# A change to a kernel

A Trainium2 kernel in raw Bass. Each change is traced through the code before it is run; then its result is given, and at the end why.

## The inputs

From the reference program:

~~~python
D_MODEL = 1024
BATCH = 1
SEQ = 256
DEPTH = 2
CTX_LEN = 256
GRID_W = 64
N_MOD = 6
RMS_EPS = 1e-6
NEG_INF = -1e30
D_POOL = D_MODEL // 2
POOL_WINDOWS = (2, 4, 8, 16)
D_POOL_GROUP = D_POOL // len(POOL_WINDOWS)
NA_HEAD_DIM = 64
D_NA = D_MODEL - D_POOL
NA_HEADS = D_NA // NA_HEAD_DIM
WIN_R = 8
WIN_C = 16
D_IN_EVEN = D_POOL + 3 * D_NA
RW_HEAD = 64
RW_HEADS = D_MODEL // RW_HEAD
DECAY_LORA = 64
AAA_LORA = 64
GATE_LORA = 128
GN_EPS = 64e-5
D_FF = 4 * D_MODEL
HEAD_DIM = 64
ROPE_DIM = HEAD_DIM // 4
ROPE_THETA = 500000.0
NORM_EPS = 1e-6
NEG_INF_2 = -1e30
FORCE_SCORE = 1e6
MOBA_HEADS = D_MODEL // (2 * HEAD_DIM)
MOBA_BLOCK = 256
MOBA_TOPK = 3
MOBA_QCHUNK = 32
DIFF_HEADS = D_MODEL // (4 * HEAD_DIM)
DIFF_VDIM = 2 * HEAD_DIM
DIFF_QCHUNK = 128
MOBA_W = MOBA_HEADS * HEAD_DIM
DIFF_QK_W = DIFF_HEADS * 2 * HEAD_DIM
DIFF_V_W = DIFF_HEADS * DIFF_VDIM
EVEN_IN = 3 * MOBA_W + 2 * DIFF_QK_W + DIFF_V_W
EVEN_MIX = MOBA_W + DIFF_V_W
NSA_GROUP = 4
CMP_BLOCK = 32
def setup_inputs(seed=0):
    out = dict(first_inputs(seed))
    for name, value in second_inputs(seed + 1).items():
        if name != "x":
            out[name + "_2"] = value
    return out
def setup_inputs(seed=0):
    import zlib
    import numpy as np
    out = dict(_drawn_inputs(seed))
    spreads = {}
    factors = {'ev_rpb': 8.0,
     'rw_w1': 8.0,
     'rw_w2': 8.0,
     'rw_a0': 3.521,
     'rw_a1': 4.479,
     'rw_a2': 4.112,
     'rw_kk': 3.099,
     'rw_lnb': 8.0,
     'norm1_g_2': 8.0,
     'norm2_g_2': 4.039,
     'final_g_2': 2.894,
     'ev_lambda_2': 8.0,
     'ev_subln_g_2': 8.0,
     'od_cmp_pos_2': 6.59,
     'od_cmp_b1_2': 8.0,
     'od_cmp_b2_2': 8.0,
     'moe_bg_2': 8.0,
     'moe_be_2': 8.0}
    for name, (base, spread) in spreads.items():
        noise = np.random.default_rng([zlib.crc32(name.encode()), seed]).standard_normal(out[name].shape)
        drawn = base * np.exp(spread * noise) if base else spread * noise
        out[name] = jnp.asarray(drawn.astype(out[name].dtype))
    for name, factor in factors.items():
        out[name] = (out[name] * factor).astype(out[name].dtype)
    return out
~~~

## The kernel

This version passes the check below. Parts that the changes do not touch are left out, as marked.

~~~python
import numpy as np
import concourse.bass as bass
from concourse import mybir
from contextlib import ExitStack
FP32 = mybir.dt.float32
FP32R = mybir.dt.float32r
INT32 = mybir.dt.int32
ALU = mybir.AluOpType
ACT = mybir.ActivationFunctionType
AX = mybir.AxisListType
P = 128
D = 1024
KT = D // P
SEQ = 256
CTX, X = 0, 1
HD = 64
# ... lines 17 to 24 left out
N_CMP = (SEQ - 32) // 16 + 1
# ... lines 26 to 34 left out
for _n, _w in (("ident", 128), ("ones", 128), ("block_ones", 128), ("swap", 128), ("cos", 256), ("sin", 256),
               ("causal", 128), ("cmp_mask", 2 * N_CMP), ("cmp_live", 2),
               ("order", 2 * 128), ("first_level", 2 * 64), ("later_levels", 2 * 5 * 64), ("ident64", 64),
               ("scan_keep", 512), ("tie", 4), ("eps", 2), ("heads", 30)):
    _const(_n, _w)
N_CONST = sum(w for _, w in CONST_COLS.values())
def constants():
    c = {}
    i = np.arange(P)
    c["ident"] = np.eye(P)
    c["ones"] = np.ones((P, P))
    c["block_ones"] = (i[:, None] // HD == i[None, :] // HD).astype(np.float64)
# ... lines 47 to 50 left out
    for p in range(P):
        d = p % HD
# ... lines 53 to 75 left out
    c["eps"] = np.broadcast_to(np.array([RMS_EPS, GN_EPS]), (P, 2))
    c["heads"] = (np.arange(30)[None, :] == 14 + i[:, None] // HD)
# ... lines 78 to 123 left out
def weight_blocks(a):
# ... lines 125 to 131 left out
    def quarters(w):
        return [b for q in range(4) for b in cols(np.asarray(w)[q * D:(q + 1) * D])]
    def halves(w):
        return list(np.asarray(w).reshape(2, KT, P, 256).transpose(0, 2, 1, 3).reshape(2, P, SLOT))
    def wide(w):
        return [np.asarray(w).reshape(2, P, D).transpose(1, 0, 2).reshape(P, SLOT)]
# ... lines 138 to 155 left out
    taken = dict.fromkeys(g, 0)
# ... lines 157 to 183 left out
def small_weights(a):
    tall = lambda w: np.asarray(w).reshape(KT, P, P).transpose(1, 0, 2).reshape(P, D)
    pair = lambda w: tall(np.concatenate([np.asarray(w)[0, 0], np.asarray(w)[0, 1]], 1))
    stack = lambda w: np.asarray(w)[0].reshape(P, D)
# ... lines 188 to 205 left out
    row, col = t // GRID_W, t % GRID_W
# ... lines 207 to 216 left out
        self.at = {}
# ... lines 218 to 223 left out
        self.own = (None, 0)
        self.counter = None
        self.at_block = 0
        self.taken = {}
# ... lines 228 to 231 left out
    def step(self, *event, by=1, sem=None):
        s = sem or self.counter
        self.count[s] = self.count.get(s, 0) + by
        self.own = (s, self.count[s])
        if event:
            self.mark(*event)
        return self.semaphore(s), by
    def mark(self, *event):
        assert event not in self.events.at, event
        self.events.at[event] = self.own
    def wait_ge(self, name, value):
        if name is not None and self.reached.get(name, 0) < value:
            self.reached[name] = value
            self.eng.wait_ge(self.semaphore(name), value)
def bass_two_blocks(nc, weights, consts, params, small, bias, pool_inv, x_t, out_t, events):
    ctx = ExitStack()
    with ctx:
# ... lines 249 to 253 left out
        def after(*event):
            if not events.known:
                return None, 0
            return events.known[event]
# ... lines 258 to 265 left out
        ps = ctx.enter_context(nc.psum_tensor("banks", [P, 8, 512], FP32))
        def cn(name, a=0, w=None, rows=slice(0, P)):
            at, width = CONST_COLS[name]
            return CN[rows, at + a:at + (a + w if w else width)]
        def pr(name, a=0, w=None, rows=slice(0, P)):
            at, width = PARAM_COLS[name]
            return PR[rows, at + a:at + (a + w if w else width)]
        def area(at, *dims):
            n = int(np.prod(dims))
            assert at + n <= ARENA, (at, dims)
            v = arena[:, at:at + n]
            if len(dims) == 1:
                return v
            names = "abcd"[:len(dims)]
            return v.rearrange(f"p ({' '.join(names)}) -> p {' '.join(names)}", **dict(zip(names, dims)))
        def psum(bank, a=0, w=512, rows=slice(0, P)):
            return ps[rows, bank, a:a + w]
# ... lines 283 to 335 left out
        def slot(j, k, width, a=0, w=None, rows=slice(0, P)):
            at = (j % N_SLOTS) * SLOT + k * width + a
            return ring[rows, at:at + (w or width)]
        bank_state = {"next": 0, "holder": [None] * 8, "open": list(range(7))}
        def take_bank(pe, key, banks=None):
            pool = banks or bank_state["open"]
            b = pool[bank_state["next"] % len(pool)]
            bank_state["next"] += 1
            if bank_state["holder"][b] is not None:
                pe.wait_ge(*after("taken", *bank_state["holder"][b]))
            bank_state["holder"][b] = key
            events.where[key] = b
            return b
        def bank_of(key):
            return events.where_known.get(key, 0)
# ... lines 351 to 371 left out
        class Splits:
# ... lines 373 to 416 left out
            def tokens(self, pe, j, key):
                b = take_bank(pe, key)
                for tt_ in range(2):
                    t = slice(tt_ * P, (tt_ + 1) * P)
# ... lines 421 to 514 left out
        def mod_vectors(v, m, chunks=range(6)):
# ... lines 516 to 518 left out
            M = MOD[m]
# ... lines 520 to 528 left out
            for chunk in chunks:
                vecs = mod_vecs(m, 4 * chunk)
                t, s = slice(chunk * KT, (chunk + 1) * KT), slice(vecs[0], vecs[-1] + 1)
                b = bias_at[:, t].unsqueeze(2).to_broadcast([P, KT, len(vecs)])
# ... lines 533 to 535 left out
            for chunk in chunks:
                if chunk in gains:
# ... lines 538 to 540 left out
                    nc.vector.scalar_tensor_tensor(part, part, plus, g.unsqueeze(2).to_broadcast([P, KT, len(vecs)]),
# ... lines 542 to 549 left out
        def load_table(act, fn):
            act.wait_ge(*after("consts"))
            act.wait_ge(*act.own)
            nc.scalar.activation(TOUCH[:, 0:1], cn("eps", 0, 1), fn).then_inc(*act.step())
        def rms_scalar(act, key, src, segs, inputs, meanwhile=None):
# ... lines 555 to 562 left out
            load_table(act, ACT.Sqrt)
            act.wait_ge(*after("sums", key))
            nc.scalar.activation(RS[:, segs[0]:segs[-1] + 1, :],
                                 psum(bank_of(("sums", key)), 0, w).rearrange("p (s t) -> p s t", t=SEQ),
                                 ACT.Sqrt, bias=cn("eps", 0, 1), scale=1.0 / D).then_inc(*act.step("taken", "sums", key))
# ... lines 568 to 635 left out
        def root_scalar(act, key, seg, at=0):
            act.wait_ge(*after("sums", key, seg))
            nc.scalar.activation(RS[:, seg, :], psum(bank_of(("sums", key, seg)), at, SEQ), ACT.Sqrt,
                                 bias=cn("eps", 0, 1), scale=1.0 / D).then_inc(*act.step("root", key, seg))
# ... lines 640 to 669 left out
        def shifted_scalar(act, key, m, half, seg):
            act.wait_ge(*after("mod_ready", m, mod_part(m, half)))
            for k in range(KT):
                act.wait_ge(*after("scaled", key, k, seg))
                nc.scalar.activation(HT[:, seg, k, :], HT[:, seg, k, :], ACT.Identity,
                                     bias=mod_col(m, 3 * half, k, seg)).then_inc(*act.step("h", key, k, seg))
# ... lines 676 to 683 left out
        def high_scalar(act, key, m, half, todo, segs):
            act.wait_ge(*after("mod_ready", m, mod_part(m, half)))
            place = split_places(key, segs)
            for k in range(KT):
                for seg in todo:
                    act.wait_ge(*after("scaled", key, k, seg))
                    nc.scalar.activation(place(k, seg)[0], HT[:, seg, k, :], ACT.Identity,
                                         bias=mod_col(m, 3 * half, k, seg)).then_inc(*act.step("h_rounded", key, k, seg))
# ... lines 692 to 704 left out
        def normed_residual_vector(v, key, m, half, seg, x=XT):
# ... lines 706 to 708 left out
            r = RS[:, seg, :].unsqueeze(1).to_broadcast([P, 2, SEQ])
# ... lines 710 to 763 left out
        def seg_of(segs):
            return slice(segs[0], segs[-1] + 1)
# ... lines 766 to 785 left out
        def fill(u, b):
            w = 512 if u < RAISE else 256
            nc.tensor.matmul(psum(b, 0, w), cn("ones"), cn("ident", 0, w), start=True, stop=True)
        def att_tensor(pe, A, then=None, first_turned=None):
# ... lines 790 to 807 left out
            def transposes(u):
# ... lines 809 to 811 left out
                for n in range(0, len(blocks), 4):
                    b = take_bank(pe, (A.name, "turned", u, n // 4))
                    for i, (col, w) in enumerate(blocks[n:n + 4]):
                        ins = nc.tensor.transpose(psum(b, i * P, P, slice(0, w)), S[:, u % A.slots, col:col + w], cn("ident"))
                    ins.then_inc(*pe.step(A.name, "turned", u, n // 4))
            def values(units):
# ... lines 818 to 827 left out
                for i, (col, w) in enumerate(blocks):
                    for u in units:
                        rows, vs = A.values(u)
                        ins = nc.tensor.matmul(psum(b, 0, P, rows), vs[i], T[0:w, u % 2, i * P:(i + 1) * P],
# ... lines 832 to 861 left out
        def att_vector_parts(v, A, between={}):
            v.stage(A.name)
            S, T, M = att_places(A)
            N = A.slots
            v.wait_ge(*after(*A.place_free))
            def maxima(u):
# ... lines 868 to 870 left out
                for i, (n, col, dst, w, mask, *times) in enumerate(A.pieces(u)):
# ... lines 872 to 874 left out
                    if times:
# ... lines 876 to 878 left out
                        if mask is not None:
                            mask = mask.unsqueeze(1).to_broadcast([P, m, w])
# ... lines 881 to 889 left out
                if A.side_by_side:
                    m, w = len(maps), maps[0][1]
                    nc.vector.tensor_reduce(M[:, u % N, 3:3 + m], s[:, 0:m * w].rearrange("p (m c) -> p m c", c=w), AX.X,
                                            ALU.max, negate=True).then_inc(*v.step())
                else:
                    for j, (c, w) in enumerate(maps):
                        nc.vector.tensor_reduce(M[:, u % N, 3 + j:4 + j], s[:, c:c + w], AX.X, ALU.max,
# ... lines 897 to 935 left out
        def att_scalar(act, A, after_exp={}, after_turned={}):
            act.stage(A.name)
            load_table(act, ACT.Exp)
            S, T, M = att_places(A)
            N = A.slots
            def exps(u):
                act.wait_ge(*after(A.name, "max", u))
                for j, (c, w) in enumerate(A.maps(u)):
                    nc.scalar.activation(S[:, u % N, c:c + w], S[:, u % N, c:c + w], ACT.Exp,
                                         bias=M[:, u % N, 3 + j:4 + j],
                                         accum_out=M[:, u % N, 6 + j:7 + j]).then_inc(*act.step())
                act.mark(A.name, "exp", u)
            def turned(u):
# ... lines 949 to 951 left out
                for n in range(0, len(blocks), 4):
# ... lines 953 to 959 left out
                    for i, m, w in runs:
                        nc.scalar.activation(T[0:w, u % 2, (n + i) * P:(n + i + m) * P],
                                             psum(b, i * P, m * P, slice(0, w)), ACT.Copy).then_inc(*act.step())
# ... lines 963 to 989 left out
        class Attention:
# ... lines 991 to 996 left out
            pre = HD ** -0.5
# ... lines 998 to 1008 left out
        def half(h):
            return slice(HD * (h % 2), HD * (h % 2) + HD)
# ... lines 1011 to 1023 left out
        def loads_pool(g):
# ... lines 1025 to 1031 left out
            g.eng.dma_start(area(8192, 4096), bias).then_inc(*g.step("bias", by=16, sem="bias_loaded"))
# ... lines 1033 to 1049 left out
        def pool_vector(v, gi, lv):
# ... lines 1051 to 1061 left out
            elif lv == gi + 1:
                inv = PINV[:, gi].unsqueeze(1).to_broadcast([P, 2, SEQ])
# ... lines 1064 to 1074 left out
        def pool_scalar(act):
            act.stage("pooling")
            for gi in range(4):
                act.wait_ge(*after("pool", gi))
                b = bank_of(("pool", gi))
                nc.scalar.activation(CAT[:, :, gi, :], psum(b).rearrange("p (s t) -> p s t", t=SEQ), ACT.Copy,
                                     scale=pr("pool_scale", gi, 1)).then_inc(*act.step("taken", "pool", gi))
            act.mark("pool_done")
        EV_IN = Splits("ev_in", ["ev_in"], [(30656, 32704), (34752, 36800)])
        def ev_in_tensor(pe):
# ... lines 1085 to 1112 left out
            for n in range(2):
                j = EV_IN.next(pe, "ev_in")
                for seg in range(2):
                    b = take_bank(pe, ("ev_v", n, seg))
                    for half_ in range(2):
                        t = slice(half_ * P, (half_ + 1) * P)
                        for m, (x, part) in enumerate([(IN_HI, 0), (IN_HI, 1), (XLO2, 0)]):
                            for k in range(KT):
                                ins = nc.tensor.matmul(psum(b, half_ * 256, 256), x[:, seg, k, t],
# ... lines 1122 to 1152 left out
        class LatentAttention(Attention):
            name, n, base = "latent_attention", 16, ATT_A
            s_w = t_w = 512
            place_free = ("bias",)
# ... lines 1157 to 1171 left out
            def values(self, u):
                h = head_of(u)[0]
                return half(h), [VA[:, i, h * HD:(h + 1) * HD] for i in range(4)]
# ... lines 1175 to 1177 left out
        class ContextAttention(LatentAttention):
# ... lines 1179 to 1191 left out
            def values(self, u):
                h = head_of(u)[0]
                return half(h), [VA[:, i, h * HD:(h + 1) * HD] for i in range(2)]
# ... lines 1195 to 1372 left out
        VP = area(25088, 8, PAIRS, HD)
        HW, HA = area(29184, 8, 2, CHUNK), area(SMALL + 5120, 8, 2, CHUNK)
        GH = area(16384, SEQ)
        LOW = {n: area(SMALL + 1024 * i, D) for i, n in enumerate(("w1", "a1", "g1", "w2", "a2", "g2"))}
# ... lines 1377 to 1451 left out
        def mixes_vector(v):
# ... lines 1453 to 1485 left out
                        rw_out(v, "wk", [out], dve_copy)
                    v.stage("mixes")
            def removal_keys(jj):
                if jj == 0:
                    kk_root_vector(v)
                elif jj == 1:
                    removal_key_vector(v, range(KT))
# ... lines 1493 to 1498 stand in the diff
        def rw_out(q, name, tiles, copy):
            q.stage("project_" + name)
            for g in tiles:
                q.wait_ge(*after(name, g))
                w = SEQ if name == "wr" else 512
                dst = RR[:, g] if name == "wr" else KR[:, g]
                copy(dst, psum(bank_of((name, g)), 0, w)).then_inc(*q.step("taken", name, g))
                q.mark(name + "_out", g)
        def rwv_out(q, share, copy, then):
            for jj in range(4):
# ... lines 1509 to 1512 left out
                for late in range(2):
                    src = psum(b, 0, 512, half(late)).rearrange("p (t a o i) -> p t a o i", t=2, o=2, i=HD)
                    dst = VP[:, 4 * seg:4 * seg + 4].rearrange("p (t c) a i -> p t c a i", c=2)[:, :, late, 2 * jj:2 * jj + 2]
                    for odd in range(2):
                        copy(dst[half(odd)], src[:, :, :, odd, :]).then_inc(*q.step())
                q.mark("taken", "wv", jj, seg)
                if jj == 3:
# ... lines 1520 to 1534 stand in the diff
                if g == 3:
                    x_sums_tensor(pe, "n1_1", [CTX])
                    pe.stage("project_wr")
            project_tensor(pe, "wr", "wr", lambda k: MIX[0][:, X, k, :], lambda k: [("mix", "r", k)], [X], "project_wr",
                           [0, 1, 2, 3, 4, 6], context_sums)
            wk_tensor(pe)
# ... lines 1541 to 1544 left out
                for k in range(KT):
                    pe.wait_ge(*after("mix", n, k))
                    ins = nc.tensor.matmul(psum(b, 0, len(segs) * SEQ), LOW[w][:, k * P:(k + 1) * P],
                                           MIX[mix][:, seg_of(segs), k, :], start=(k == 0), stop=(k == KT - 1))
                ins.then_inc(*pe.step("low_" + n))
            low_rank("w", "w1", 0, [CTX, X])
            low_rank("a", "a1", 1, [CTX, X])
# ... lines 1552 to 1567 stand in the diff
                j = next_block(pe, "wv")
                for seg in range(2):
                    if (jj, seg) == (3, 1):
                        wkv_tensor(pe, 1)
                        pe.stage("project_wv")
                    b = take_bank(pe, ("wv", jj, seg), range(6))
                    for t in range(2):
# ... lines 1575 to 1588 left out
        def features_scalar(act):
            def squares(tiles):
                for t in tiles:
                    act.wait_ge(*after("wk_out", t))
                    nc.scalar.activation(root_of(t), KR[:, t], ACT.Square, scale=pr("kk", t, 1)).then_inc(*act.step("kk_squares", t))
# ... lines 1594 to 1617 left out
            def after_block(jj):
                if jj == 0:
                    act.wait_ge(*after("low_g"))
                    nc.scalar.activation(GH, psum(bank_of(("low_g",)), 0, SEQ), ACT.Sigmoid).then_inc(*act.step("taken", "low_g"))
                    load_table(act, ACT.Sqrt)
                    act.wait_ge(*after("taken", "kk_sum"))
                    nc.scalar.activation(HEAD_ROOT, HEAD_ROOT, ACT.Sqrt).then_inc(*act.step("kk_root"))
# ... lines 1625 to 1635 stand in the diff
            nc.vector.reciprocal(HEAD_ROOT, HEAD_ROOT).then_inc(*v.step("kk_inverse"))
        def removal_key_vector(v, tiles):
            v.wait_ge(*after("low_g"))
            v.wait_ge(*v.own)
            for t in tiles:
                v.wait_ge(*after("kk_spread", t))
                nc.vector.scalar_tensor_tensor(KK[:, t], KR[:, t], pr("kk", t, 1), psum(bank_of(("kk_spread", t))),
                                               ALU.mult, ALU.mult).then_inc(*v.step("taken", "kk_spread", t))
        DECAY = float(np.exp(-0.5))
        at = 4096
# ... lines 1646 to 1651 left out
        at = 30208
# ... lines 1653 to 1663 left out
        AR_OF = [WK["AR"], slots_area(5120, 2, PAIRS, 128)]
        XI_OF = [WK["XI"], slots_area(7168, 2, PAIRS, 64)]
        KK_FREE, KR_FREE = ([x[:, :, d * P:(d + 1) * P] for d in range(2)] for x in (KK, KR))
        def bm_of(c, d):
            return KK_FREE[d] if c >= 4 and c % 2 else WK["BM"][:, d]
        def gm_of(c, d):
            return KR_FREE[d] if c >= 4 and c % 2 else WK["GM"][:, d]
# ... lines 1671 to 1677 stand in the diff
                return c
            return 3 - c if c < 4 else 11 - c
        def flat(v):
            return v.rearrange("p a b -> p (a b)")
        def bank3(key, w=64):
            return psum(bank_of(key)).rearrange("p (a b) -> p a b", b=w)
        def pairs_matmul(pe, key, terms, width=64, pairs=range(PAIRS), ready=()):
# ... lines 1685 to 1695 left out
        def pairs_turned(pe, key, src, ready=()):
            for part in range(2):
# ... lines 1698 to 1700 left out
                for n in range(4):
                    ins = nc.tensor.transpose(psum(b, n * P, P, slice(0, 64)), src[:, 4 * part + n, :], cn("ident"))
                ins.then_inc(*pe.step(*key, part))
        def turned_out(act, key, dst):
            for part in range(2):
                act.wait_ge(*after(*key, part))
                src = psum(bank_of(key + (part,)), 0, 512, slice(0, 64)).rearrange("p (a h i) -> p a h i", h=2, i=64)
# ... lines 1708 to 1713 left out
        def wkv_tensor(pe, part):
# ... lines 1715 to 1732 left out
            def seed(c, d):
# ... lines 1734 to 1741 left out
                nc.tensor.matmul(psum(b), cn("ident"), flat(XI_OF[c % 2][:, d]), start=True, stop=True).then_inc(
# ... lines 1743 to 1846 left out
        def wkv_scalar(act, first):
# ... lines 1848 to 1854 left out
            def decays(c, d):
                E, L, C = (WK[n][:, d] for n in ("E", "L", "C"))
                act.wait_ge(*after("running", c, d))
                nc.scalar.activation(DEND[:, c % 2, d], C[:, :, 63] if d == 0 else C[:, :, 0], ACT.Exp,
                                     scale=-DECAY).then_inc(*act.step("decay_end", c, d))
                nc.scalar.activation(flat(E), flat(E), ACT.Exp, scale=-DECAY).then_inc(*act.step("before", c, d))
                nc.scalar.activation(flat(L), flat(C), ACT.Exp, scale=DECAY).then_inc(*act.step("inverse_decay", c, d))
                if c >= 4:
                    act.wait_ge(*act.own)
                    nc.scalar.activation(flat(C), flat(C), ACT.Exp, scale=-DECAY).then_inc(*act.step("decay", c, d))
# ... lines 1865 to 1888 left out
            for c in range(8):
# ... lines 1890 to 1893 left out
                for lv in range(1, LEVELS):
# ... lines 1895 to 1902 left out
                    if lv == 1 and not ahead:
                        load_table(act, ACT.Sqrt)
# ... lines 1905 to 1926 left out
        def wkv_vector(v, part):
# ... lines 1928 to 1930 left out
            def over_steps(name, d=0):
                return pr(name, d * KT, KT).unsqueeze(2).to_broadcast([P, PAIRS, 64])
            def tokens(c, d):
                return slice(place_of(c, d) * CHUNK, place_of(c, d) * CHUNK + CHUNK)
            def x_tokens(c, d):
                return slice(tokens(c, d).start - SEQ, tokens(c, d).stop - SEQ)
            def raw_in(c):
                for n, buf, bias_name in (("w", WK["L"], "w0"), ("a", WK["A"], "a0")):
                    bias_ = pr(bias_name).rearrange("p (d a) -> p a d", d=2)
                    for part in range(2):
                        own = slice(4 * part, 4 * part + 4)
                        v.wait_ge(*after(n + "_raw", c, part))
                        tt(buf[:, :, own, :].rearrange("p d a i -> p a d i"),
                           psum(bank_of((n + "_raw", c, part))).rearrange("p (a d i) -> p a d i", d=2, i=CHUNK),
                           bias_[:, own, :].unsqueeze(3).to_broadcast([P, 4, 2, CHUNK]), add).then_inc(
                               *v.step("taken", n + "_raw", c, part))
                    v.mark(n + "_in", c)
            def running(c, d):
# ... lines 1949 to 1954 left out
                else:
                    tt(E, C[:, :, 63:64].to_broadcast([P, PAIRS, 64]), C, sub).then_inc(*v.step())
# ... lines 1957 to 1994 left out
            def state(c, d):
                main = c >= 4
                S = WK["S"][:, d]
                end = DEND[:, c % 2, d].unsqueeze(2).to_broadcast([P, PAIRS, 64])
# ... lines 1999 to 2003 left out
                        nc.vector.tensor_copy(ys, src).then_inc(*v.step("taken", "y", c, d))
# ... lines 2005 to 2017 left out
            def masked(name, c, d, dst):
                w = 128 if c >= 4 else 64
                for i, pairs in enumerate(order_parts(c)):
                    n = len(pairs)
                    mask = cn("order", d * 128, w).unsqueeze(1).to_broadcast([P, n, w])
# ... lines 2023 to 2026 left out
            def first_inverse(c, d):
                XI, bm = XI_OF[c % 2][:, d], bm_of(c, d)
                I = cn("ident64").unsqueeze(1).to_broadcast([P, PAIRS, 64])
                first = cn("first_level", 64 * (1 - d), 64).unsqueeze(1).to_broadcast([P, PAIRS, 64])
# ... lines 2031 to 2066 left out
            for c in range(8):
                ahead = c < 7
                for lv in range(1, LEVELS):
                    for d in range(2):
                        mask = cn("later_levels", (d * 5 + lv - 1) * 64, 64).unsqueeze(1).to_broadcast([P, PAIRS, 64])
# ... lines 2072 to 2096 left out
                if not ahead:
                    spread_vector(v, Y_SPREAD)
                    stt(CENTRE, cn("block_ones"), -1.0 / HD, cn("ident"), mul, add).then_inc(*v.step("centre"))
# ... lines 2100 to 2109 left out
        def readout_tensor(pe):
            pe.stage("readout")
            pe.wait_ge(*after("recurrence_done"))
            for part in range(4):
                b = take_bank(pe, ("yc", part), range(6))
                for n in range(2):
                    ins = nc.tensor.matmul(psum(b, n * SEQ, SEQ), CENTRE, WK["Y"][:, 2 * part + n], start=True, stop=True)
                ins.then_inc(*pe.step("yc", part))
# ... lines 2118 to 2133 stand in the diff
                act.wait_ge(*after("yc", part))
# ... lines 2135 to 2142 stand in the diff
            for t in range(KT):
                v.wait_ge(*after("yc_square", t // 2))
                stt(YL[:, t], psum(bank_of(("yc", t // 2)), (t % 2) * SEQ, SEQ), pr("lng", t, 1), GATE[:, t],
                    ALU.mult, ALU.mult).then_inc(*v.step())
                if t % 2:
                    v.mark("taken", "yc", t // 2)
            v.wait_ge(*after("taken", "y_var"))
            nc.vector.reciprocal(Y_ROOT, Y_ROOT).then_inc(*v.step("y_inverse"))
            for part in range(4):
                two = slice(2 * part, 2 * part + 2)
                v.wait_ge(*after("y_spread", part))
                tt(YL[:, two], YL[:, two], psum(bank_of(("y_spread", part))).rearrange("p (a b) -> p a b", b=SEQ),
                   ALU.mult).then_inc(*v.step("taken", "y_spread", part))
# ... lines 2156 to 2176 left out
        VV = area(31200, 2, D)
# ... lines 2178 to 2242 left out
        class CausalAttention(Attention):
# ... lines 2244 to 2261 left out
            def values(self, u):
                h, qt = head_of(u)
                return half(h), [VV[:, i, h * HD:(h + 1) * HD] for i in range(qt + 1)]
# ... lines 2265 to 2267 left out
        class DifferentialAttention(CausalAttention):
# ... lines 2269 to 2286 left out
            def values(self, u):
                h, qt = divmod(u, 2)
                return slice(0, P), [VV[:, i, 512 + h * P:512 + (h + 1) * P] for i in range(qt + 1)]
# ... lines 2290 to 2299 left out
        def subln_scalar(act):
# ... lines 2301 to 2304 left out
            load_table(act, ACT.Sqrt)
            for h in range(4):
                act.wait_ge(*after("head_sum", h))
                nc.scalar.activation(RAW[:, 4 + h], psum(bank_of(("head_sum", h)), 0, SEQ), ACT.Sqrt,
                                     bias=cn("eps", 0, 1), scale=1.0 / P).then_inc(*act.step("taken", "head_sum", h))
# ... lines 2310 to 2319 left out
        TOK = [rounded("token_high", 0, 2, D), rounded("token_low", 4096, 2, D)]
# ... lines 2321 to 2326 left out
        YS = [rounded("slots_y_high", 0, 2, D), rounded("slots_y_low", 4096, 2, D)]
# ... lines 2328 to 2330 left out
        at = 24064
        for n, dims in (("logits", (2, 20)), ("max", (2,)), ("group", (2, 4)), ("tie", (2,)), ("less", (2, 4)),
# ... lines 2333 to 2361 left out
        def moe_tensor(pe, l):
# ... lines 2363 to 2367 left out
            for k in range(KT):
                pe.wait_ge(*after("h", f"n2_{l + 2}", k, X))
                for t in range(2):
                    tile = HT[:, X, k, t * P:(t + 1) * P]
                    n = 2 * t + k // 4
                    ins = nc.tensor.transpose(psum(turned[n], (k % 4) * P, P), tile, cn("ident"))
# ... lines 2374 to 2387 left out
            pe.wait_ge(*after("group", l))
            G = ROUTE["group"]
            nc.tensor.matmul(psum(b, 0, 4), sort_const("earlier"), G[:, 0], start=True, stop=True)
            nc.tensor.matmul(psum(b, 4, 4), sort_const("earlier"), G[:, 1], start=True, stop=False)
# ... lines 2392 to 2438 left out
            def turn(u):
                pe.wait_ge(*after("hidden", l, u))
                b = events.where[("gu", l, u)]
                for h in range(2):
                    ins = nc.tensor.transpose(psum(b, h * P, P), AE[:, u % 3, h * P:(h + 1) * P], cn("ident"))
                ins.then_inc(*pe.step("hidden_t", l, u))
            def down(u):
# ... lines 2446 to 2455 left out
                for h in range(2):
                    a_hi, a_lo = AT_HI[:, u % 3, h * P:(h + 1) * P], AT_LO[:, u % 3, h * P:(h + 1) * P]
                    for n, b in enumerate(banks):
                        at_ = h * D + n * 512
# ... lines 2460 to 2485 left out
            for n in range(3):
                b = take_bank(pe, ("places_t", l, n), range(6))
                for w in range(2 * n, min(2 * n + 2, WINDOWS)):
                    for t in range(2):
                        ins = nc.tensor.transpose(psum(b, (w % 2) * SEQ + t * P, P), PLACES[:, t, w * P:(w + 1) * P],
                                                  cn("ident"))
# ... lines 2492 to 2510 left out
        def moe_vector(v, l):
# ... lines 2512 to 2515 left out
            def step(ins):
                ins.then_inc(*v.step())
                v.wait_ge(*v.own)
# ... lines 2519 to 2525 left out
            def four(x):
                return x.unsqueeze(2).to_broadcast([P, 2, 4])
            def first_max(x, m, o, t):
                step(nc.vector.tensor_reduce(m, x, AX.X, ALU.max))
                step(tt(o, x, four(m), ALU.is_equal))
                step(tt(o, o, cn("tie").unsqueeze(1).to_broadcast([P, 2, 4]), ALU.mult))
                step(nc.vector.tensor_reduce(t, o, AX.X, ALU.max))
                tt(o, o, four(t), ALU.is_equal).then_inc(*v.step())
            first_max(GL, R["max"], R["group"], R["tie"])
            v.mark("group", l)
            v.wait_ge(*v.own)
            tt(R["less"], GL, four(R["max"]), ALU.subtract).then_inc(*v.step("group_less", l))
            step(tt(R["big"], R["logits"][:, :, 4:20].rearrange("p t (g e) -> p t g e", e=4),
                    R["group"].unsqueeze(3).to_broadcast([P, 2, 4, 4]), ALU.mult))
            step(nc.vector.tensor_reduce(R["own"], R["big"].rearrange("p t g e -> p t e g"), AX.X, ALU.add))
# ... lines 2541 to 2544 left out
            step(nc.vector.tensor_reduce(R["full"], count, AX.X, ALU.max))
            step(ts(F, count, R["full"], None, ALU.is_equal))
            step(tt(F, F, cn("tie"), ALU.mult))
            step(nc.vector.tensor_reduce(R["tie3"], F, AX.X, ALU.max))
            step(ts(F, F, R["tie3"], None, ALU.is_equal))
            step(tt(R["turns"], sort_const("turn").rearrange("p (a b) -> p a b", b=4),
                    F.unsqueeze(1).to_broadcast([P, 8, 4]), ALU.mult))
            step(nc.vector.tensor_reduce(R["starts"], R["turns"], AX.X, ALU.add))
            nc.vector.tensor_copy(FIRST_BLOCKS[:, 4 * l:4 * l + 4], R["starts"][:, 4:8]).then_inc(*v.step("first_blocks", l))
            tt(R["at"], psum(b, 0, 8).rearrange("p (a b) -> p a b", b=4),
               R["starts"][:, 0:4].unsqueeze(1).to_broadcast([P, 2, 4]), ALU.add).then_inc(*v.step("taken", "counts", l))
            v.wait_ge(*v.own)
            step(tt(R["at"], R["at"], R["group"], ALU.mult))
            step(nc.vector.tensor_reduce(R["place"], R["at"], AX.X, ALU.add))
            step(tt(R["places"], R["place"].unsqueeze(2).to_broadcast([P, 2, WINDOWS]),
                    sort_const("window").unsqueeze(1).to_broadcast([P, 2, WINDOWS]), ALU.subtract))
            def one_hot(a, n):
                slots = sort_const("slot").unsqueeze(1).unsqueeze(1).to_broadcast([P, 2, n, P])
                own = R["places"][:, :, a:a + n].unsqueeze(3).to_broadcast([P, 2, n, P])
# ... lines 2564 to 2566 left out
            for n in (0, 2, 1, 3):
                t, c = n // 2, slice((n % 2) * 512, (n % 2) * 512 + 512)
# ... lines 2569 to 2590 left out
            step(nc.vector.tensor_reduce(R["sum"], R["less"], AX.X, ALU.add))
# ... lines 2592 to 2604 left out
            def slots_low(w):
                for n, b in enumerate(y_banks(w)):
                    c = slice(n * 512, n * 512 + 512)
# ... lines 2608 to 2648 left out
        def moe_scalar(act, l):
            act.stage(f"router{l}")
            R = ROUTE
            for n in (0, 2, 1, 3):
                t, c = n // 2, slice((n % 2) * 512, (n % 2) * 512 + 512)
# ... lines 2654 to 2719 left out
        VC = area(B2 + 3244, 4, HD)
# ... lines 2721 to 2755 left out
        def od_scalar(act):
            act.stage("project_od")
            for b_, (kind, n) in enumerate(OD_BLOCKS):
                OD.high(act, b_ + OD.ahead)
                if b_ == 3:
                    for k in range(KT):
                        act.wait_ge(*after("h_low", "n1_3", k))
                        nc.scalar.activation(HT[:, X, k, :], HT[:, X, k, :], ACT.Identity,
                                             bias=mod_col(3, 0, k, X)).then_inc(*act.step("h", "n1_3", k, X))
# ... lines 2765 to 2768 left out
                elif kind == "k":
                    for i in range(2):
                        act.wait_ge(*after("odk", 2 * n + i))
                        for head, half_ in ((0, 0), (0, 1), (1, 0), (1, 1)):
                            ins = nc.scalar.activation(RK[half(half_), n, 2 * i + head],
# ... lines 2774 to 2803 left out
        def windows_vector(v):
            v.wait_ge(*after("taken", "odk", 3))
            v.wait_ge(*v.own)
            for which, src in ((0, KRT[:, 0]), (1, RK[:, 1])):
                for h in range(2):
                    for g in range(4):
                        rows = half(h)
                        base = src[rows, g, :]
                        lo = base[:, 0:240].rearrange("p (n l o) -> p l n o", l=8, o=2)[:, :, :, h]
                        hi = base[:, 16:256].rearrange("p (n l o) -> p l n o", l=8, o=2)[:, :, :, h]
                        pos = pr("cmp_pos", which * 16, 16, rows)
                        for part, s in ((0, lo), (1, hi)):
                            nc.vector.tensor_tensor(
                          BK[rows, which, 8 * part:8 * part + 8, g, :], s,
                          pos[:, 8 * part:8 * part + 8].unsqueeze(2).to_broadcast([HD, 8, N_CMP]), ALU.add).then_inc(*v.step())
            v.mark("windows")
        def compress_tensor(pe):
# ... lines 2821 to 2844 left out
            for g in range(4):
                for ft in range(2):
                    ins = nc.tensor.matmul(psum(b, g * HD, HD, slice(0, N_CMP)), HC[:, 1, ft, g * N_CMP:(g + 1) * N_CMP],
                                           w2(1, ft), start=(ft == 0), stop=(ft == 1))
            ins.then_inc(*pe.step("cmp_v2"))
        def compress_scalar(act):
            act.stage("compress")
            for which in range(2):
                for ft in range(2):
                    act.wait_ge(*after("cmp", which, ft, 1))
                    nc.scalar.activation(HC[:, which, ft], psum(bank_of(("cmp", which, ft)), 0, 4 * N_CMP),
                                         ACT.Gelu_apprx_tanh, bias=pr("cmp_b1", which * 2 + ft, 1)).then_inc(*act.step("taken", "cmp", which, ft))
                    act.mark("cmp_hidden", which, ft)
            act.wait_ge(*after("cmp_k2"))
            nc.scalar.activation(KC, psum(bank_of(("cmp_k2",)), 0, 4 * N_CMP), ACT.Identity,
                                 bias=pr("cmp_b2k")).then_inc(*act.step("taken", "cmp_k2"))
        def compress_vector(v):
            v.stage("compress")
            v.wait_ge(*after("cmp_v2"))
            r = slice(0, N_CMP)
            nc.vector.tensor_tensor(VC[r], psum(bank_of(("cmp_v2",)), 0, 256, r).rearrange("p (a b) -> p a b", b=HD),
                                    pr("cmp_b2v", rows=r).unsqueeze(1).to_broadcast([N_CMP, 4, HD]), ALU.add).then_inc(*v.step("taken", "cmp_v2"))
# ... lines 2867 to 2882 left out
        def compressed_turned(pe):
            for part in range(2):
                b = take_bank(pe, ("compressed_turned", part))
                pe.wait_ge(*after("compressed_weights"))
                for i in range(4):
                    at_ = 16 * part + 4 * i
                    ins = nc.tensor.transpose(psum(b, i * P, P), CW[:, at_:at_ + 4, :].rearrange("p a b -> p (a b)"),
                                              cn("ident"))
# ... lines 2891 to 2895 left out
        def compressed_maxima(v):
# ... lines 2897 to 2900 left out
            mask = cn("cmp_mask").rearrange("p (q n) -> p q n", n=N_CMP).unsqueeze(1).to_broadcast([P, 8, 2, N_CMP])
            for odd in range(2):
                src = psum(bank_of(("compressed", odd)), 0, 256).rearrange("p (a q n) -> p a q n", q=2, n=16)
                dst = CW[:, 16 * odd:16 * odd + 16, :].rearrange("p (a q) n -> p a q n", q=2)
                nc.vector.scalar_tensor_tensor(dst[:, :, :, 0:N_CMP], src[:, :, :, 0:N_CMP], HD ** -0.5, mask,
                                               ALU.mult, ALU.add).then_inc(*v.step("taken", "compressed", odd))
            v.wait_ge(*v.own)
            nc.vector.tensor_reduce(CM[:, 0, :], w, AX.X, ALU.max).then_inc(*v.step())
            v.wait_ge(*v.own)
            nc.vector.tensor_tensor(w, w, CM[:, 0, :].unsqueeze(2).to_broadcast([P, 32, N_CMP]), ALU.subtract).then_inc(
                *v.step("compressed_max"))
        def compressed_weights(v):
            v.wait_ge(*after("compressed_exp"))
            w = CW[:, :, 0:N_CMP]
            nc.vector.tensor_reduce(CM[:, 1, :], w, AX.X, ALU.add).then_inc(*v.step())
# ... lines 2916 to 2923 left out
            nc.vector.tensor_tensor(w, w, CM[:, 1, :].unsqueeze(2).to_broadcast([P, 32, N_CMP]), ALU.mult).then_inc(
# ... lines 2925 to 2939 left out
        class SparseAttention(Attention):
# ... lines 2941 to 2967 left out
            def values(self, u):
                h, qt = head_of(u)
                g, n = h // 4, qt + 1
                return half(h), ([VS[:, i, g * HD:(g + 1) * HD] for i in range(n)]
                                 + [VW[:, i, g * HD:(g + 1) * HD] for i in range(n)])
            def more_values(self, u):
                h, qt = head_of(u)
                block, i = divmod(compressed_place(u), 4)
                rows = slice(32 * i, 32 * i + N_CMP)
                return ((VC[rows, h // 4], CT[rows, block, :]),)
# ... lines 2978 to 3062 left out
        def _(eng):
# ... lines 3064 to 3071 left out
            load_table(act, ACT.Sqrt)
# ... lines 3073 to 3105 left out
            load_table(act, ACT.Sqrt)
# ... lines 3107 to 3110 left out
            load_table(act, ACT.Sqrt)
# ... lines 3112 to 3117 left out
            load_table(act, ACT.Sqrt)
# ... lines 3119 to 3122 left out
            load_table(act, ACT.Sqrt)
# ... lines 3124 to 3211 left out
def kernel(**inputs):
# ... lines 3213 to 3217 left out
    arrays = {
# ... lines 3219 to 3222 left out
        "bias": position_bias(a["ev_rpb"]),
# ... lines 3224 to 3226 left out
    def build(events):
        nc = bacc.Bacc("TRN2", target_bir_lowering=False, num_devices=1)
        aps = [nc.dram_tensor(n, arrays[n].shape, FP32, kind="ExternalInput").ap()
               for n in ("weights", "consts", "params", "small", "bias", "pool_inv", "x_t")]
# ... lines 3231 to 3236 left out
    return np.ascontiguousarray(out.transpose(2, 1, 0).reshape(1, SEQ, D))
~~~

## The check

Each version is built for the chip and then run in the instruction-level simulator with its race detector on. The run must end, and the outputs must be finite and agree with the reference within bounds. A version can fail by a data race, a semaphore race, a deadlock, NaN or inf, wrong values, a read of memory that it has not written, or a refusal by the build. The simulator fills memory that was never written with NaN and refuses most reads of bytes that still belong to an earlier tile.

## Change 1, to the kernel above

~~~diff
--- before.py
+++ after.py
@@ -1493,6 +1493,7 @@
                     wkv_vector(v, 0)
                 elif jj == 2:
                     wkv_vector(v, 1)
+            heads_vector(v)
             rwv_out(v, 1, dve_copy, removal_keys)
             v.mark("features")
             v.wait_ge(*v.own)
@@ -1520,15 +1521,25 @@
                     q.mark("wv_out", share)
                 q.stage("removal_key")
                 then(jj)
+        HEADS, HEAD_OF = area(16640, 142), area(16784, 16)
+        def heads_vector(v):
+            v.wait_ge(*v.own)
+            nc.vector.memset(HEADS, 0.0).then_inc(*v.step())
+            nc.vector.tensor_reduce(HEAD_OF, cn("ident").rearrange("p (g h) -> p h g", g=4)[:, 0:16], AX.X, ALU.add).then_inc(
+                *v.step())
+            v.wait_ge(*v.own)
+            nc.vector.tensor_copy(HEADS[:, 14:142].rearrange("p (g h) -> p g h", g=4)[:, :, 0:2],
+                                  cn("heads", 14, 2).unsqueeze(1).to_broadcast([P, 4, 2])).then_inc(*v.step("heads"))
         def root_of(t):
             return area(30208 + 512 * t, 512)
         def head_rows(t):
-            return cn("heads", 14 - 2 * t, 16)
-        def head_columns(t, spread):
-            return spread[:, t * P:(t + 1) * P]
+            return HEADS[:, 14 - 2 * t:14 - 2 * t + P]
+        def spread_part(t, group, spread, roots):
+            rows = slice(32 * group, 32 * group + 16)
+            return spread[rows, t * P:(t + 1) * P], roots[rows]
         def spread_vector(v, spread):
             nc.vector.tensor_copy(spread.rearrange("p (a b) -> p a b", b=HD),
-                                  cn("ident", 0, 16, slice(0, 16)).unsqueeze(2).to_broadcast([16, 16, HD])).then_inc(*v.step())
+                                  HEAD_OF.unsqueeze(2).to_broadcast([P, 16, HD])).then_inc(*v.step())
         def features_tensor(pe):
             mv = lambda i, segs: (lambda k: MIX[i % 2][:, seg_of(segs), k, :])
             def context_sums(g):
@@ -1552,16 +1563,17 @@
             pe.stage("project_wv")
             def kk_sums():
                 b = take_bank(pe, ("kk_sum",), [6])
+                pe.wait_ge(*after("heads"))
                 for t in range(KT):
                     pe.wait_ge(*after("kk_squares", t))
-                    ins = nc.tensor.matmul(psum(b, 0, 512, slice(0, 16)), head_rows(t), root_of(t), start=(t == 0),
+                    ins = nc.tensor.matmul(psum(b), head_rows(t), root_of(t), start=(t == 0),
                                            stop=(t == KT - 1))
                 ins.then_inc(*pe.step("kk_sum"))
             def kk_spread(tiles):
                 for t in tiles:
                     b = take_bank(pe, ("kk_spread", t), range(6))
                     pe.wait_ge(*after("kk_inverse"))
-                    nc.tensor.matmul(psum(b), head_columns(t, SPREAD), HEAD_ROOT, start=True, stop=True).then_inc(
+                    nc.tensor.matmul(psum(b), *spread_part(t, t % 4, SPREAD, HEAD_ROOT), start=True, stop=True).then_inc(
                         *pe.step("kk_spread", t))
             pe.wait_ge(*after("mix", "v", KT - 1))
             for jj in range(4):
@@ -1625,11 +1637,11 @@
                 elif jj == 1:
                     wkv_scalar(act, first=True)
             rwv_out(act, 0, act_copy, after_block)
-        HEAD_ROOT = area(30208, 512)[0:16]
-        SPREAD = area(31232, D)[0:16]
+        HEAD_ROOT = area(30208, 512)
+        SPREAD = area(31232, D)
         def kk_root_vector(v):
             v.wait_ge(*after("kk_sum"))
-            nc.vector.tensor_scalar(HEAD_ROOT, psum(bank_of(("kk_sum",)), 0, 512, slice(0, 16)), 1e-24, None, ALU.max).then_inc(
+            nc.vector.tensor_scalar(HEAD_ROOT, psum(bank_of(("kk_sum",))), 1e-24, None, ALU.max).then_inc(
                 *v.step("taken", "kk_sum"))
             spread_vector(v, SPREAD)
             v.wait_ge(*after("kk_root"))
@@ -1671,7 +1683,7 @@
         VT, GATE = KK[:, :, SEQ:], KR[:, :, SEQ:]
         RKS, YL = area(30208, KT, SEQ), area(32256, KT, SEQ)
         YSQ = area(4096, KT, SEQ)
-        Y_ROOT, Y_SPREAD, CENTRE = area(6144, SEQ)[0:16], area(6400, D)[0:16], area(7424, P)
+        Y_ROOT, Y_SPREAD, CENTRE = area(6144, SEQ), area(6400, D), area(7424, P)
         WORK_BANKS, INVERSE_BANKS = [0, 1, 2, 3, 4], [5, 6]
         def place_of(c, d):
             if d == 0:
@@ -2118,16 +2130,18 @@
             b = take_bank(pe, ("y_var",), [6])
             for t in range(KT):
                 pe.wait_ge(*after("yc_square", t // 2))
-                ins = nc.tensor.matmul(psum(b, 0, SEQ, slice(0, 16)), head_rows(t), YSQ[:, t], start=(t == 0),
+                ins = nc.tensor.matmul(psum(b, 0, SEQ), head_rows(t), YSQ[:, t], start=(t == 0),
                                        stop=(t == KT - 1))
             ins.then_inc(*pe.step("y_var"))
-            for part in range(4):
-                b = take_bank(pe, ("y_spread", part), range(6))
-                pe.wait_ge(*after("y_inverse"))
-                for n in range(2):
-                    ins = nc.tensor.matmul(psum(b, n * SEQ, SEQ), head_columns(2 * part + n, Y_SPREAD), Y_ROOT,
+            spread = [take_bank(pe, ("y_spread", part), range(6)) for part in range(4)]
+            pe.wait_ge(*after("y_inverse"))
+            for n in range(2):
+                for part in range(4):
+                    t = 2 * part + n
+                    ins = nc.tensor.matmul(psum(spread[part], n * SEQ, SEQ), *spread_part(t, part, Y_SPREAD, Y_ROOT),
                                            start=True, stop=True)
-                ins.then_inc(*pe.step("y_spread", part))
+                    if n:
+                        ins.then_inc(*pe.step("y_spread", part))
         def readout_scalar(act):
             act.stage("readout")
             for part in range(4):
@@ -2135,8 +2149,8 @@
                 nc.scalar.activation(YSQ[:, 2 * part:2 * part + 2], psum(bank_of(("yc", part))).rearrange(
                     "p (a b) -> p a b", b=SEQ), ACT.Square).then_inc(*act.step("yc_square", part))
             act.wait_ge(*after("y_var"))
-            nc.scalar.activation(Y_ROOT, psum(bank_of(("y_var",)), 0, SEQ, slice(0, 16)), ACT.Sqrt,
-                                 bias=cn("eps", 1, 1, slice(0, 16)), scale=1.0 / HD).then_inc(*act.step("taken", "y_var"))
+            nc.scalar.activation(Y_ROOT, psum(bank_of(("y_var",)), 0, SEQ), ACT.Sqrt,
+                                 bias=cn("eps", 1, 1), scale=1.0 / HD).then_inc(*act.step("taken", "y_var"))
         def readout_vector(v):
             v.stage("readout")
             stt, tt = nc.vector.scalar_tensor_tensor, nc.vector.tensor_tensor
~~~

### Trace

1. The diff, hunk by hunk.
- Hunk 1: `heads_vector(v)` is called on VectorE before `rwv_out(v, 1, ...)`.
- Hunk 2: new `HEADS` (arena 16640, 142 wide) and `HEAD_OF` (16784, 16 wide); `head_rows` becomes 128 columns of `HEADS`; `spread_part` slices partitions `32*group` to `+16`; `spread_vector` copies from `HEAD_OF` on 128 partitions.
- Hunk 3: `kk_sums` waits on `"heads"` and writes bank 6 on 128 partitions; `kk_spread` uses group `t % 4`.
- Hunk 4: `HEAD_ROOT`, `SPREAD` and the `kk_sum` read grow to 128 partitions.
- Hunk 5: `Y_ROOT`, `Y_SPREAD` grow likewise.
- Hunk 6: `y_var` writes 128 partitions; four `y_spread` banks are taken first, loops swapped, group `part`.
- Hunk 7: the `y_var` Sqrt and its bias cover 128 partitions.

2. Placement. `GH = area(16384, SEQ)` ends at 16640, `HEADS` covers 16640 to 16782, `HEAD_OF` 16784 to 16800. No overlap among them. `MIX`, `KK`, `KR`, `RR` and most of `WK` are placed in lines left out, so whether they reach 16640 to 16800 cannot be told. `HEADS` has to survive until `y_var` and `HEAD_OF` until `spread_vector(v, Y_SPREAD)` at c = 7. Of the printed areas, `area(8192, 4096)` ends at 12288 and `VP` starts at 25088.

3. `heads_vector` itself. The memset and the reduce write disjoint ranges; `v.wait_ge(*v.own)` stands between the memset and the copy into `HEADS`. The view of `ident` is [P, 32, 4]; `[:, 0:16]` keeps h below 16, and the sum over g gives `HEAD_OF[p, h] = 1` where p % 32 == h. The copy writes `HEADS[p, 14 + 32g + j] = (p // 64 == j)` for j in 0, 1 and g in 0..3; the last column is 14 + 96 + 1 = 111. All operands are fp32 in SBUF.

4. `head_rows(t)`. t = 0 takes columns 14..142, t = 3 takes 8..136, t = 7 takes 0..128; all inside 142. The ones fall at output row m = 32g + 2t + j. For t = 7, g = 3, j = 1, m = 111. So rows 32g..32g+15 hold the 16 head sums four times over, and rows 32g+16..32g+31 receive zero from every matmul. `start=(t == 0)` opens bank 6 on all four quadrants.

5. Can the wait on `"heads"` deadlock? `heads_vector` waits only on VectorE's own counter and precedes `rwv_out`. The VectorE work before it is unchanged. A cycle would need that earlier work to wait on TensorE events after `kk_sums`; `kk_root_vector`, which waits on `"kk_sum"`, runs inside `rwv_out`, later. The call site of `kk_sums` is left out; the printed lines show no cycle.

6. The zero rows on the key path: do they give inf? `tensor_scalar(HEAD_ROOT, ..., 1e-24, None, ALU.max)` lifts them to 1e-24, Sqrt gives about 1e-12, `reciprocal` about 1e12. Finite in fp32. On the readout path the bias `cn("eps", 1, 1)` is `GN_EPS` on all partitions (`np.broadcast_to(..., (P, 2))`), so the zero rows give sqrt(64e-5) = 0.0253 and a reciprocal near 39.5. The spread matmuls read neither set of rows.

7. Wider writes over shared bytes. `HEAD_ROOT` is the range of `root_of(0)`, `SPREAD` (31232 to 32256) that of `root_of(2)` and `root_of(3)`. Both are written after `v.wait_ge(*after("kk_sum"))`, which fires on the last matmul of the group. The Trainium skill, "TensorE: Matmul & The Clock Gate", states that matmuls start and end in program order, so every read of the squares is done. `Y_ROOT` (6144), `Y_SPREAD` (6400 to 7424) and `CENTRE` (7424) are disjoint, and `YSQ` ends at 6144. These lie in the range that `at = 4096` hands to work buffers in lines left out. The column ranges and the times of writing are unchanged; only partitions 16..127 are new, and a conflict would need a buffer living solely there.

8. `HEAD_OF` written and read on VectorE: the wait inside `heads_vector` follows the reduce's increment, which covers both later reads. `SPREAD` is read by TensorE after `"kk_inverse"`; ScalarE's in-place Sqrt waits `"taken", "kk_sum"`, and the reciprocal waits `"kk_root"`. The increment for `"kk_inverse"` comes from a later VectorE instruction than the spread copy, on a queue the skill gives as strict FIFO.

9. Values of the spread. `SPREAD[p, a*64 + b] = (p % 32 == a)`. For tile t, group g, lhsT row r (partition 32g + r) and column m is 1 where r == 2t + m // 64, and rhs row r is the inverse root of head r. Output row m gets head 2t + m // 64, as before. t = 0: group 0, heads 0, 1. t = 5: group 1, partitions 32..47, heads 10, 11. t = 7: group 3, partitions 96..111, heads 14, 15.

10. Operand legality. Both operands start at the same partition, 0, 32, 64 or 96, with 16 rows; output starts at partition 0 with 128 columns. The same skill page allows row tile positions at those four starts when they match the operands. Whether the builder derives the position 96 unasked is not printed. Its remark on a quadrant 3 bug concerns column groups of the XBUS table.

11. Row tiles and banks. The Trainium skill, "PSUM — Partial Sum Buffer", warns that different row tiles must not write one bank at once. `kk_spread`: each t takes its own bank from `range(6)`, so neighbours t, t+1 (different groups) differ in bank. With eight tiles over six banks, t = 6 reuses the bank of t = 0 if the calls are consecutive, and `take_bank` then waits `"taken", "kk_spread", 0`, which VectorE gives after `"kk_spread", 0`. Closed by that wait.

12. Readout banks. With counter k at the first `yc`: `yc` takes k..k+3, `y_var` advances to k+5, `y_spread` takes k+5, k+6, k+7, k+8 mod 6: four distinct banks; parts 1, 2, 3 reuse those of `yc` 0, 1, 2. The takes wait `"taken", "yc"`, marked by VectorE after `"yc_square"` only, before it waits on `y_var`; no cycle. Bank `spread[part]` is written twice, both by group `part`: one row tile per bank. n = 0 writes columns 0..256, n = 1 columns 256..512; the second `start=True` clears bits, not data, and nothing accumulates. The increment on n = 1 covers n = 0 through program-order completion, and VectorE reads at `"y_spread", part` while later matmuls hit other banks. The event count remains four.

13. A following full-array matmul into a spread bank goes through `take_bank` and its `"taken"` wait; those call sites are left out.

14. Weighing. No printed line yields a race, cycle, inf or wrong index. Left open are the owners of 16640 to 16800 over the recurrence and the builder's handling of operands at partition 96. The riskiest new access is the pair of row-tiled writes into one `y_spread` bank, closed by `spread_part(t, part, ...)` keeping one group per bank. The forecast is a pass.

Verdict before the run: it passes the check (chance of passing: 64 in 100).

### Result

The version passed the check. It also gave the right result on a Trainium2 chip.

## Why change 1 passed

A near version failed with a data race:

~~~text
PsumBankConflict: PSUM bank conflict (core 0): PE WRITE(banks) and the earlier PE WRITE(banks) both use PSUM bank 4, partitions 0-31, and nothing orders them: the earlier instruction is PE instruction #8265 and engine PE is only synchronized with PE instructions through #8264. PSUM collision: two Tensor Engine matmuls from different row tiles (stationary operands at SBUF partitions 0 and 32, tiling mode 32x128) write the same PSUM bank quadrant (partitions 0-127 and 0-127) without ordering. The PE array runs different row tiles of one tiling mode concurrently; on trn2 this is NRT error 1004 (PSUM_COLLISION) at 4 or more fp32 columns per matmul and silently wrong sums at 1-2 columns.
[cut]
~~~

From that version to this one:

~~~diff
--- before.py
+++ after.py
@@ -1535,6 +1535,6 @@
         def head_rows(t):
             return HEADS[:, 14 - 2 * t:14 - 2 * t + P]
-        def spread_part(t, spread, roots):
-            rows = slice(32 * (t % 4), 32 * (t % 4) + 16)
+        def spread_part(t, group, spread, roots):
+            rows = slice(32 * group, 32 * group + 16)
             return spread[rows, t * P:(t + 1) * P], roots[rows]
         def spread_vector(v, spread):
@@ -1574,5 +1574,5 @@
                     b = take_bank(pe, ("kk_spread", t), range(6))
                     pe.wait_ge(*after("kk_inverse"))
-                    nc.tensor.matmul(psum(b), *spread_part(t, SPREAD, HEAD_ROOT), start=True, stop=True).then_inc(
+                    nc.tensor.matmul(psum(b), *spread_part(t, t % 4, SPREAD, HEAD_ROOT), start=True, stop=True).then_inc(
                         *pe.step("kk_spread", t))
             pe.wait_ge(*after("mix", "v", KT - 1))
@@ -2136,12 +2136,11 @@
             spread = [take_bank(pe, ("y_spread", part), range(6)) for part in range(4)]
             pe.wait_ge(*after("y_inverse"))
-            for half_ in range(2):
-                for n in range(2):
-                    for part in (2 * half_, 2 * half_ + 1):
-                        t = 2 * part + n
-                        ins = nc.tensor.matmul(psum(spread[part], n * SEQ, SEQ), *spread_part(t, Y_SPREAD, Y_ROOT),
-                                               start=True, stop=True)
-                        if n:
-                            ins.then_inc(*pe.step("y_spread", part))
+            for n in range(2):
+                for part in range(4):
+                    t = 2 * part + n
+                    ins = nc.tensor.matmul(psum(spread[part], n * SEQ, SEQ), *spread_part(t, part, Y_SPREAD, Y_ROOT),
+                                           start=True, stop=True)
+                    if n:
+                        ins.then_inc(*pe.step("y_spread", part))
         def readout_scalar(act):
             act.stage("readout")
~~~

The change spreads the 16-row matmuls over four row tiles: `spread_part` starts both operands at partition `32 * group`. The easiest place to break is `readout_tensor`, where each bank `spread[part]` receives two matmuls, n = 0 and n = 1. The rule comes from the Trainium skill, "PSUM — Partial Sum Buffer": different row tiles may not write one bank at the same time, and software must keep them apart. The message states the same rule.

The near version took the rows from `32 * (t % 4)` with `t = 2 * part + n`. For part 0 that gives t = 0 and 1, partitions 0 and 32; for part 2, t = 4 and 5, again 0 and 32. Those are the message's "stationary operands at SBUF partitions 0 and 32" on bank 4, with no wait between the two writes. The message names no tile, but `kk_spread` uses the same groups in both versions and the readout loop is all else that differs in effect, so the pair is two such writes of one `y_spread` bank.

This version passes `spread_part(t, part, Y_SPREAD, Y_ROOT)`, so both writes to a bank use the same row tile. The values do not change, since `HEADS` and `HEAD_OF` repeat the 16 heads in all four groups. `kk_spread` keeps `t % 4` in both versions; there each t takes a bank of its own through `take_bank`, with its `"taken"` wait.

The trace in hindsight. Step 12 decided it: "written twice, both by group `part`: one row tile per bank" is the line the near version lacks. Steps 2, 5, 7 and 13 rested on left-out lines and step 10 on unprinted behaviour of the builder, and each said so; step 11 assumed consecutive `kk_spread` calls, also marked. The result settles the two doubts of step 14: nothing live lies over 16640 to 16800 while `HEADS` and `HEAD_OF` are needed, and the build accepts operands at partition 96. The simulator pass shows right values in simulation; the chip run shows that the row-tiled matmuls give them on hardware too.

To carry over. When a change moves small-K matmul operands to start partitions 0, 32, 64 and 96, list for each PSUM bank the start partition of every matmul that writes it between two waits. Two different row tiles of one tiling mode that write one bank quadrant need a wait or an explicit drain between them, or separate banks or quadrants, even at disjoint columns.
